# A change to a kernel

A Trainium2 kernel in raw Bass. Each change is traced through the code before it is run; then its result is given, and at the end why.

## The inputs

From the reference program:

~~~python
D_MODEL = 1024
BATCH = 1
SEQ = 256
DEPTH = 2
HEAD_DIM = 64
N_HEADS = D_MODEL // HEAD_DIM
MIX_WIDTH = N_HEADS * HEAD_DIM
N_MIXERS = 3
Q_BLOCK = 128
ROPE_THETA = 10000.0
EPS = 1e-6
NEG_INF = -1e30
BIG = 1e30
SCALE = HEAD_DIM ** -0.5
NSA_KV_HEADS = 4
NSA_CMP_LEN = 32
NSA_CMP_STRIDE = 16
NSA_SLC_LEN = 64
NSA_TOPK = 16
NSA_WINDOW = 512
NSA_Q_BLOCK = 64
A_IN = MIX_WIDTH + 6 * NSA_KV_HEADS * HEAD_DIM + 3 * N_HEADS + MIX_WIDTH
SWA_KV_HEADS = 2
SWA_WINDOW = 128
B_IN = MIX_WIDTH + 2 * SWA_KV_HEADS * HEAD_DIM + MIX_WIDTH
C_IN = 3 * MIX_WIDTH + N_HEADS + MIX_WIDTH
DEPTH_2 = 1
CHUNK = 64
N_META = 16
QBLK = 128
SB_HEADS = 8
SB_HEAD_DIM = D_MODEL // SB_HEADS
DF_HEADS = 8
DF_HEAD_DIM = D_MODEL // (2 * DF_HEADS)
SB_W = SB_HEADS * SB_HEAD_DIM
DF_QK_W = DF_HEADS * 2 * DF_HEAD_DIM
DF_V_W = DF_HEADS * 2 * DF_HEAD_DIM
IN_W = 3 * SB_W + 2 * DF_QK_W + DF_V_W
D_FF = -(-(8 * D_MODEL) // (3 * 256)) * 256
_drawn_inputs = setup_inputs
def setup_inputs(seed=0):
    out = dict(first_inputs(seed))
    for name, value in second_inputs(seed + 1).items():
        if name != "x":
            out[name + "_2"] = value
    return out
def setup_inputs(seed=0):
    import zlib
    import numpy as np
    out = dict(_drawn_inputs(seed))
    spreads = {}
    factors = {'norm_gains': 6.056,
     'a_q_gain': 8.0,
     'a_k_gain': 8.0,
     'a_cmp_pos': 3.177,
     'b_q_gain': 8.0,
     'b_k_gain': 8.0,
     'b_sinks': 64.0,
     'b_gate_2': 22.488,
     'lam_q1_2': 24.248,
     'subln_g_2': 71.064,
     'meta_2': 8.0,
     'norm_mix_g_2': 8.0,
     'w_gate_2': 4.451,
     'lam_k1_2': 7.657,
     'lam_q2_2': 8.0,
     'lam_k2_2': 8.0,
     'w_br_sb_2': 5.866,
     'norm_ffn_g_2': 8.0,
     'w_ffn_gate_2': 3.647,
     'w_ffn_up_2': 3.422,
     'w_ffn_down_2': 3.42}
    for name, (base, spread) in spreads.items():
        noise = np.random.default_rng([zlib.crc32(name.encode()), seed]).standard_normal(out[name].shape)
        drawn = base * np.exp(spread * noise) if base else spread * noise
        out[name] = jnp.asarray(drawn.astype(out[name].dtype))
    for name, factor in factors.items():
        out[name] = (out[name] * factor).astype(out[name].dtype)
    return out
~~~

## The kernel

This version passes the check below. Parts that the changes do not touch are left out, as marked.

~~~python
from contextlib import ExitStack
import numpy as np
import concourse.bass as bass
from concourse import mybir
F = mybir.dt.float32
R = mybir.dt.float32r
B16 = mybir.dt.bfloat16
I32 = mybir.dt.int32
ACT = mybir.ActivationFunctionType
ALU = mybir.AluOpType
X = mybir.AxisListType.X
P = 128
D = 1024
T = 256
KT = D // P
HD = 64
NH = 16
EPS = 1e-6
# ... lines 19 to 25 left out
RING = 4
SLOT = 1024
COL = (0, P + MP)
W_H = 2 * P + MP + P
KEYS = 2 * P + MP
C_ID, C_CB, C_CM, C_BM, C_IF, C_SM, C_END = 0, 128, 160, 192, 200, 232, 360
# ... lines 32 to 37 left out
    for tt in range(2):
# ... lines 39 to 59 left out
    first = {}
# ... lines 61 to 115 left out
def program(nc, io, out):
    chunks, first, NSUB = weight_plan(io)
    sub_of = []
    for n, (view, a, b, subs, how, s0) in enumerate(chunks):
        for j in range(subs):
            sub_of.append((n, j))
    with ExitStack() as ctx:
        def sb(name, shape, dt=F):
# ... lines 124 to 127 left out
        h_hi = sb("h_hi", [P, KT, W_H], R)
        h_lo = sb("h_lo", [P, KT, W_H], R)
        o1_hi = sb("o1_hi", [P, KT, T], R)
        o1_lo = sb("o1_lo", [P, KT, T], R)
        o2 = sb("o2", [P, 2, KT, T], R)
        o2_hi, o2_lo = o2[:, 0], o2[:, 1]
        ar = sb("ar", [P, 14848])
        xres = sb("xres", [P, 2, D])
        xn = sb("xn", [P, 2 * D])
        tmp = sb("tmp", [P, 1792])
# ... lines 138 to 140 left out
        id_slope = sb("id_slope", [P, 2, P], R)
        gb = sb("gb", [P, 6, HD])
        gcol = sb("gcol", [P, 56])
        sub_g = sb("sub_g", [P, P])
        small = sb("small", [P, 760])
        ps = [ctx.enter_context(nc.psum_tensor(f"bank{i}", [P, 512], F)) for i in range(8)]
        S = {}
# ... lines 148 to 162 left out
        ident = cst[:, C_ID:C_ID + P]
# ... lines 164 to 196 left out
        odf = ar[:, 4352:6400].rearrange("p (t n) -> p t n", t=2)
        merged = ar[:, 7424:9472].rearrange("p (a n) -> p a n", a=8)
# ... lines 199 to 217 left out
        r0, r1 = sm[:, 506:522], sm[:, 522:538]
# ... lines 219 to 221 left out
        osd = sm[:, 672:720]
# ... lines 223 to 226 left out
        vrep = tmp[0:64, 256:512].rearrange("p (g r c) -> p g r c", g=4, r=4)
        k2 = tmp[0:64, 512:576]
        k2s = tmp[0:64, 576:640]
        kcd = tmp[0:64, 640:768]
        w2 = tmp[0:64, 1536:1664].rearrange("p (k n) -> p k n", k=2)
        gain_row = tmp[:, 0:D]
        rstd_diag = tmp[:, D:D + T].rearrange("p (t n) -> p t n", t=2)
        def rawsub(s):
            n, j = sub_of[s]
            view, a, b, subs, how, s0 = chunks[n]
            t = raw[:, n % RAW, 0:a * b].rearrange("p (a b) -> p a b", a=a)
            if how == "rows":
                return t[:, j * a // subs:(j + 1) * a // subs, :], a // subs, b
            return t[:, :, j * b // subs:(j + 1) * b // subs], a, b // subs
# ... lines 241 to 246 stand in the diff
        block = ctx.enter_context(nc.Block())
        JOBS = (
            [(qt, hs, (0, 1)) for a in range(0, NH, 2) for qt, hs in ((1, (a,)), (1, (a + 1,)), (0, (a, a + 1)))],
# ... lines 250 to 252 left out
        JQ = (6, 3)
# ... lines 254 to 263 left out
        def _(sp):
# ... lines 265 to 270 left out
            def weights(n):
                view, a, b, subs, how, s0 = chunks[n]
# ... lines 273 to 290 left out
            sp.dma_start(sub_g[:, :], io["subln_g"].partition_broadcast(P)[:, 0]).then_inc(S["ld_misc"], 16)
# ... lines 292 to 313 left out
        def _(pe):
# ... lines 315 to 323 left out
            def tm_half(s, j, kt, xh_, xl_, banks, width=512, k_first=0, k_last=KT - 1):
                wh, wl = split(w_hi, s), split(w_lo, s)
                for i, (lh, ll) in enumerate(zip(xh_(kt), xl_(kt))):
                    last = three(ps[banks[i]][:, 0:width], lh, ll, wh[:, j, :], wl[:, j, :], kt == k_first, kt == k_last)
                return last
            def tm_panel(name_s, xh_, xl_, banks, width=512, rows=2):
                for q in range(KT // rows):
                    s = name_s + q
                    weights_ready(s)
                    for j in range(rows):
                        last = tm_half(s, j, rows * q + j, xh_, xl_, banks, width)
                    last.then_inc(S["sub_used"], 1)
# ... lines 336 to 345 left out
            hx = lambda t: lambda kt: [t[:, kt, COL[i]:COL[i] + P] for i in range(2)]
            hxm = lambda t: lambda kt: [t[:, kt, c:c + P] for c in (COL[0], COL[1], KEYS)]
            ox = lambda t: lambda kt: [t[:, kt, P * i:P * i + P] for i in range(2)]
# ... lines 349 to 361 left out
            def first_panel(name_s, xh_, xl_, banks, ready, base):
                for tt in range(2):
                    for q in range(4):
# ... lines 365 to 367 left out
                        if q % 2 == 0:
                            pe.wait_ge(S[ready], base + 2 * tt + q // 2 + 1)
# ... lines 370 to 375 left out
            def head_transposes(e0, base, srcs):
                for e, src in enumerate(srcs, e0):
                    if e >= 4:
                        pe.wait_ge(S["tq_dve"], base + e - 3)
# ... lines 380 to 391 left out
            def attention(phase, z0):
# ... lines 393 to 418 left out
                def pv(j):
                    qt, heads, brs = jobs[j]
                    quad = j // JQ[phase]
                    pe.wait_ge(S["pt_sb"], j0 + j + 1)
                    if j % JQ[phase] == 0 and quad >= 2:
                        pe.wait_ge(S["og_ready"], 4 * phase + quad - 1)
                    i = 0
                    for h in heads:
                        lo, c = 64 * (h % 2), T * (h // 2 % 2) + P * qt
                        g = h // KV[phase]
                        for br in brs:
                            for kt in range(qt + 1):
                                last = mm(ps[6 + quad % 2][lo:lo + 64, c:c + P], vv[br][:, kt, 64 * g:64 * g + 64],
                                          xn[:, 512 * (j % 2) + P * i:512 * (j % 2) + P * i + P],
# ... lines 433 to 435 left out
                for j in range(n + 3):
# ... lines 437 to 439 left out
                        z_tiles(phase, z0, 3 + j, 4 + j)
                    if 2 <= j <= n + 1:
# ... lines 442 to 455 stand in the diff
            pe.wait_ge(S["ld_rows"], 48)
            nc.tensor.transpose(ps[7][:, 0:56], rows_in, ident[0:56, 0:56]).then_inc(S["gcol_ps"], 1)
            tm_panel(first["a_q"] + 4, hx(h_hi), hx(h_lo), (2, 3))
            tm_panel(first["a_c"], hx(h_hi), hx(h_lo), (4, 5))
            pe.wait_ge(S["gcol_sb"], 1)
            tm_panel(first["a_s"], hx(h_hi), hx(h_lo), (6, 7))
            pe.wait_ge(S["rp_free"], 6)
            pe.wait_ge(S["rp_act"], 6)
            tm_panel(first["a_w"], hx(h_hi), hx(h_lo), (4, 5))
            tm_panel(first["a_gl"], hx(h_hi), hx(h_lo), (2, 3), width=48, rows=8)
# ... lines 466 to 495 left out
            nc.tensor.transpose(ps[3][:, 256:320], kcd, ident[0:64, 0:64]).then_inc(S["cm_ps3"], 1)
# ... lines 497 to 506 left out
            for j in range(4):
                last = nc.tensor.transpose(ps[3][:, P * j:P * j + P], pc[:, P * j:P * j + P], ident)
# ... lines 509 to 514 left out
                       pcT.rearrange("p (t h n) -> p t h n", t=2, h=2)[:, :, half, :], start=True, stop=True)
                if f % 2:
                    o.then_inc(S["cm_o"], 1)
# ... lines 518 to 524 stand in the diff
            pe.wait_ge(S["rp_free"], 12)
            tm_panel(first["b_kv"], hx(h_hi), hx(h_lo), (4, 5), width=256, rows=4)
            z_tiles(1, first["b_z"], 0, 2)
# ... lines 528 to 530 left out
            head_transposes(2, 12, q_tiles(1))
            z_tiles(1, first["b_z"], 2, 3)
            head_transposes(4, 12, k_tiles(2, 2))
# ... lines 534 to 540 stand in the diff
            last.then_inc(S["m_ps"], 1)
            pe.wait_ge(S["m_h"], 1)
            norm_transposes(2)
            for f in range(8):
                if f >= 4:
                    pe.wait_ge(S["fm_act"], f - 3)
                fm_tile(first["sq"] + f, hq(h_hi), hq(h_lo), ps[f % 4][:, 0:T], 2 if f == 0 else None)
            for f in range(8):
# ... lines 549 to 552 left out
                fm_tile(first["sk"] + f, hk(h_hi), hk(h_lo), ps[f % 4][:, 0:KEYS])
# ... lines 554 to 575 left out
            for quad in range(2):
                base = 12 * quad
                for hh in range(4):
                    h = 4 * quad + hh
                    b = ps[3 + hh % 2]
                    if hh >= 2:
                        pe.wait_ge(S["zb_sp"], 5 * quad + hh - 1)
# ... lines 583 to 591 left out
                for hh in range(4):
                    pe.wait_ge(S["zb_lo"], 5 * quad + hh + 1)
                    if hh >= 2:
                        pe.wait_ge(S["zb_la"], 5 * quad + hh - 1)
# ... lines 596 to 605 left out
                pe.wait_ge(S["zb_lo"], 5 * quad + 5)
# ... lines 607 to 614 left out
                pe.wait_ge(S["zb_a"], 5 * quad + 5)
                for hh in range(4):
                    h = 4 * quad + hh
                    pe.wait_ge(S["zb_am"], 4 * quad + hh + 1)
                    if hh >= 2:
                        pe.wait_ge(S["zb_olo"], 4 * quad + hh - 1)
# ... lines 621 to 634 left out
            def d_scores(u):
                h, c = u // 2, u % 2
                if c == 0:
                    pe.wait_ge(S["idsl"], h + 1)
# ... lines 639 to 646 left out
                mm(b[:, 160:448], dqT[lo:lo + 64, h, P:T], dkT[lo:lo + 64, h, 0:KEYS], start=False, stop=True).then_inc(S["d_ps"], 1)
            def d_transposes(h):
# ... lines 649 to 655 left out
                nc.tensor.transpose(ps[5][0:MP, P:T], w[:, 288:320], ident).then_inc(S["d_tr"], 1)
            def d_pv(h):
                pe.wait_ge(S["d_wt"], 2 * h + 2)
                if h >= 2:
                    pe.wait_ge(S["d_o"], h - 1)
# ... lines 661 to 677 left out
                    d_pv(h - 2)
            pe.wait_ge(S["gt_t"], 16)
            for f in range(8):
# ... lines 681 to 687 stand in the diff
                        k = 4 * half + j
                        last = nc.tensor.transpose(ps[4 + 2 * tt + half][:, P * j:P * j + P], odf[:, tt, P * k:P * k + P], ident)
                    last.then_inc(S["ot_ps"], 1)
            pe.wait_ge(S["ot_lo"], 12)
            for f in range(8):
                if f < 4:
                    pe.wait_ge(S["y_sb"], f + 5)
# ... lines 695 to 703 stand in the diff
            s = first["ffn"]
            def down(p, s):
                pe.wait_ge(S["f_lo"], p + 1)
# ... lines 707 to 727 left out
        def _(act):
            nxt = [0]
            A = nc.scalar.activation
            def split_hi_to(n):
                while nxt[0] < min(n, NSUB):
                    s = nxt[0]
                    c = sub_of[s][0]
                    act.wait_ge(S[f"raw{c % RAW}"], 16 * (c // RAW + 1))
                    if s >= RING:
                        act.wait_ge(S["sub_used"], s - RING + 1)
                    nc.scalar.copy(split(w_hi, s), rawsub(s)[0]).then_inc(S["hi_ready"], 1)
                    nxt[0] += 1
# ... lines 740 to 756 left out
            def head_item(done, bank, nq, v_dst, v_src, nth, free_need):
# ... lines 758 to 766 left out
                A(tmp[:, 1024:1024 + nq], ps[bank][:, 0:nq], ACT.Square).then_inc(S["rp_act"], 1)
            def q_hi(e, base, tt, half):
                act.wait_ge(S["tq_ps"], base + e + 1)
                b = tbank(e)[:, :].rearrange("p (a n) -> p a n", a=4)
                for u, (lo, inc) in enumerate(((0, "act"), (64, "tq_hi"))):
                    nc.scalar.copy(q_st[lo:lo + 64, 4 * half:4 * half + 4, u, P * tt:P * tt + P], b[lo:lo + 64]).then_inc(S[inc], 1)
            def key_hi(e, base, br, tt, groups):
                act.wait_ge(S["tq_ps"], base + e + 1)
# ... lines 775 to 820 left out
            s0 = first["a_q"]
            split_hi_to(s0 + 4)
            act.wait_ge(S["staged"], 1)
            A(tmp[:, 0:128], tmp[:, 128:256], ACT.Sin).then_inc(S["staged"], 1)
# ... lines 825 to 838 left out
            for tt in range(2):
                A(gate[:, tt].rearrange("p b h -> p (b h)"), ps[2 + tt][:, 0:48], ACT.Tanh, scale=0.5).then_inc(S["gl_t"], 1)
# ... lines 841 to 847 left out
            A(xg, xg, ACT.Tanh, scale=0.7978845608028654).then_inc(S["cm_t"], 1)
# ... lines 849 to 854 left out
            A(pc, pc, ACT.Exp).then_inc(S["cm_exp"], 1)
# ... lines 856 to 878 left out
            split_hi_to(first["b_out"] + RING)
            act.wait_ge(S["ld_meta"], 16)
            A(ar[0:META, D:2 * D], ar[0:META, 0:D], ACT.Square, accum_out=m_st[:, 0:1]).then_inc(S["m_sq"], 1)
            norm_stats(2, first["b_out"])
            split_hi_to(first["sq"] + RING)
            norm_hi(2)
            for f in range(8):
                split_hi_to(first["sq"] + f + RING)
                act.wait_ge(S["sub_used"], first["sq"] + f + 1)
                A(sqT[:, f, :], ps[f % 4][:, 0:T], ACT.Copy, scale=float(P) ** -0.5).then_inc(S["fm_act"], 1)
            split_hi_to(first["sv"] + RING)
            for j in range(2):
                split_hi_to(first["sv"] + 4 * j + 4 + RING - 1)
# ... lines 892 to 920 stand in the diff
                    w = 384 if hh < 4 else T
                    A(xn[:, 384 * hh:384 * hh + w], xn[:, 384 * hh:384 * hh + w], ACT.Exp).then_inc(S["zb_a"], 1)
                for hh in range(4):
                    split_hi_to(base + 8 + hh + RING - 1)
                    act.wait_ge(S["zb_o"], 4 * quad + hh + 1)
                    nc.scalar.copy(o1_hi[:, 4 * quad + hh, :], ps[3 + hh % 2][:, 0:T]).then_inc(S["zb_ohi"], 1)
# ... lines 927 to 932 stand in the diff
                if u >= 4:
                    act.wait_ge(S["d_tr"], h - 1)
                b = ps[2 + c]
                t = tmp[:, 896 * (h % 2) + 448 * c:896 * (h % 2) + 448 * c + 448]
                A(t[:, 0:160], b[:, 0:160], ACT.Exp, bias=nmax[:, 2 * u:2 * u + 1], accum_out=sums[:, 2 * u:2 * u + 1]).then_inc(S["act"], 1)
                A(t[:, 160:448], b[:, 160:448], ACT.Exp, bias=nmax[:, 2 * u + 1:2 * u + 2], accum_out=sums[:, 2 * u + 1:2 * u + 2]).then_inc(S["d_p"], 1)
                split_hi_to(first["gate"] + u + RING)
                act.wait_ge(S["sub_used"], first["gate"] + u + 1)
# ... lines 941 to 952 stand in the diff
            s = first["ffn"]
            a_hi = o2_hi[:, :, :].rearrange("p a n -> p (a n)")
            for p in range(FFP):
                split_hi_to(s + 2 + RING)
# ... lines 957 to 959 left out
                A(ffa[:, p % 2, :], ps[p % 2][:, :], ACT.Tanh, scale=0.5).then_inc(S["f_t"], 1)
                split_hi_to(s + 3 + RING)
# ... lines 962 to 964 left out
                nc.scalar.copy(a_hi[:, 512 * (p % 2):512 * (p % 2) + 512], ffa[:, 2 + p % 2, :]).then_inc(S["f_hi"], 1)
                s += 4 if p == 0 else 6
            split_hi_to(NSUB)
            for tt in range(2):
                act.wait_ge(S["x_new"], 14 + 2 * tt)
                A(xn[:, D * tt:D * tt + D], xres[:, tt, :], ACT.Square, accum_out=osd[:, 46 + tt:47 + tt]).then_inc(S["fin_sq"], 1)
        @block.vector
        def _(dve):
# ... lines 973 to 975 left out
            def link(ins):
                chain[0] += 1
                ins.then_inc(S["dve"], 1)
                dve.wait_ge(S["dve"], chain[0])
            def split_lo_to(n):
                while nxt[0] < min(n, NSUB):
# ... lines 982 to 985 left out
                    V.tensor_tensor(split(w_lo, s), rawsub(s)[0], split(w_hi, s).bitcast(F), ALU.subtract).then_inc(S["lo_ready"], 1)
                    nxt[0] += 1
            def norm_lo(n):
                for i in range(4):
# ... lines 990 to 992 left out
                    V.tensor_tensor(h_lo[:, 4 * half:4 * half + 4, c:c + P], ps[4 + i][:, :].rearrange("p (a n) -> p a n", a=4),
                                    h_hi[:, 4 * half:4 * half + 4, c:c + P].bitcast(F), ALU.subtract).then_inc(S["n_lo"], 1)
            def norm_gain(n, half, tt):
                dve.wait_ge(S[f"ld_gain{n}"], 16)
                a = 512 * half
                V.tensor_tensor(xn[:, D * tt + a:D * tt + a + 512], xres[:, tt, a:a + 512], gain_row[:, a:a + 512], ALU.mult).then_inc(S["n_xn"], 1)
            def rope_item(i, done_act, bank, heads, tab, tt, out, norm_i):
                w = heads * HD
                dve.wait_ge(S["rp_act"], done_act)
                if norm_i is not None:
                    link(V.tensor_reduce(rp_ss[:, 0:heads], tmp[:, 1024:1024 + w].rearrange("p (h d) -> p h d", d=HD), X, ALU.add))
                    V.tensor_scalar(rp_va[:, 0:heads], rp_ss[:, 0:heads], 1.0 / HD, EPS, ALU.mult, ALU.add).then_inc(S["rp_sum"], 1)
# ... lines 1005 to 1008 left out
                V.tensor_tensor(t1, b, bc(C, [P, heads, HD], 1), ALU.mult).then_inc(S["dve"], 1)
                V.tensor_tensor(t2[:, :, 0:32], b[:, :, 32:64], bc(Sn[:, 0:32], [P, heads, 32], 1), ALU.mult).then_inc(S["dve"], 1)
                V.tensor_tensor(t2[:, :, 32:64], b[:, :, 0:32], bc(Sn[:, 32:64], [P, heads, 32], 1), ALU.mult).then_inc(S["rp_free"], 1)
# ... lines 1012 to 1014 left out
                if norm_i is None:
                    V.tensor_tensor(out, bc(t1, [P, heads, 2, HD], 2), bc(t2, [P, heads, 2, HD], 2), ALU.add).then_inc(S["rp_out"], 1)
# ... lines 1017 to 1023 left out
                else:
                    V.tensor_tensor(out, t1, bc(rp_rs[:, 0:heads], [P, heads, HD], 2), ALU.mult).then_inc(S["rp_out"], 1)
# ... lines 1026 to 1035 left out
            def q_lo(e, base, hi_at, tt, half):
                dve.wait_ge(S["tq_hi"], hi_at + 1)
                b = tbank(e)[:, :].rearrange("p (a n) -> p a n", a=4)
                for u, (lo, to) in enumerate(((0, 64), (64, 0))):
                    dst = q_st[to:to + 64, 4 * half:4 * half + 4, u, P * tt:P * tt + P]
                    hi_ = q_st[lo:lo + 64, 4 * half:4 * half + 4, u, P * tt:P * tt + P]
                    V.tensor_tensor(dst, b[lo:lo + 64], hi_.bitcast(F), ALU.subtract).then_inc(S["tq_dve" if u else "dve"], 1)
# ... lines 1043 to 1052 left out
            def attention(phase, z0):
# ... lines 1054 to 1067 left out
                def weigh(j):
                    qt, heads, brs = jobs[j]
                    nb, c = 4 // (qt + 1), VROWS * (j % 8)
                    dve.wait_ge(S["p_exp"], j0 + j + 1)
                    f, sm_ = facs[:, c:c + nb], sums[:, c:c + nb]
                    if phase:
                        link(V.tensor_tensor(f, facs[:, 32 + c:32 + c + nb], sm_, ALU.add))
                        link(V.reciprocal(f, f))
                    else:
                        h = heads[0]
                        link(V.reciprocal(f, sm_))
                        fv = f.rearrange("p (h b) -> p h b", b=2)
                        link(V.tensor_tensor(fv, fv, gate[:, qt, 1:3, h:h + nb // 2].rearrange("p b h -> p h b"), ALU.mult))
                    t = tmp[:, 512 * (j % 3):512 * (j % 3) + 512].rearrange("p (r n) -> p r n", r=nb)
                    V.tensor_tensor(t, t, bc(f, [P, nb, P * (qt + 1)], 2), ALU.mult).then_inc(S["p_ready"], 1)
# ... lines 1083 to 1091 left out
                def low(q):
                    dve.wait_ge(S["ot_hi"], 4 * phase + q + 1)
                    for f in (2 * q, 2 * q + 1):
                        v = lambda t: t[:, f, 0:2 * COL[1]].rearrange("p (a b) -> p a b", b=COL[1])[:, :, 0:P]
                        V.tensor_tensor(v(h_lo), og[:, f, :].rearrange("p (a b) -> p a b", b=P), v(h_hi).bitcast(F), ALU.subtract)\
# ... lines 1097 to 1109 stand in the diff
                            dve.wait_ge(S["z_free"], 8 * phase + 8)
                        take(q)
                    q = quad_at(phase, j - 1)
                    if q is not None:
                        low(q)
            def out_lo(phase, th, tl):
                for i in range(4):
                    tt, half = i // 2, i % 2
                    dve.wait_ge(S["ot_hi"], 4 * phase + i + 1)
                    V.tensor_tensor(tl[:, 4 * half:4 * half + 4, P * tt:P * tt + P], ps[4 + i][:, :].rearrange("p (a n) -> p a n", a=4),
                                    th[:, 4 * half:4 * half + 4, P * tt:P * tt + P].bitcast(F), ALU.subtract).then_inc(S["ot_lo"], 1)
            def residual(n, s0):
                for panel in range(2):
                    split_lo_to(s0 + 4 * panel + 4 + RING - 1)
                    dve.wait_ge(S["sub_used"], s0 + 4 * panel + 4)
# ... lines 1125 to 1296 left out
            V.tensor_scalar(m_st[:, 1:2], m_st[:, 0:1], 1.0 / D, EPS, ALU.mult, ALU.add).then_inc(S["m_var"], 1)
# ... lines 1298 to 1328 left out
            def take_dqkv(n):
                while fill[0] < n:
                    i = fill[0]
                    if i < 16:
                        split_lo_to(first["dq"] + i + RING)
                        dve.wait_ge(S["sub_used"], first["dq"] + i + 1)
                        if i < 8:
                            V.tensor_scalar(dqT[:, i, :], ps[i % 2][:, 0:T], HD ** -0.5, None, ALU.mult).then_inc(S["fm_dve"], 1)
                        else:
                            V.tensor_copy(dkT[:, i - 8, :], ps[i % 2][:, 0:KEYS]).then_inc(S["fm_dve"], 1)
                    else:
                        split_lo_to(first["dq"] + i + RING)
                        if i % 4 == 3:
                            j = (i - 16) // 4
                            dve.wait_ge(S["sub_used"], first["dq"] + i + 1)
                            for k in range(3):
                                V.tensor_copy(dv[:, k, 512 * j:512 * j + 512], ps[k][:, :]).then_inc(S["dv_free"], 1)
                    fill[0] += 1
            sp_hi = o2_hi[:, :, :].rearrange("p a n -> p (a n)")
            sp_lo = o2_lo[:, :, :].rearrange("p a n -> p (a n)")
            dve.wait_ge(S["fm_dve"], 8)
            for quad in range(2):
                base = 12 * quad
                def sp_low(hh):
                    w = 384 if hh < 4 else T
                    dve.wait_ge(S["zb_hi"], 5 * quad + hh + 1)
                    V.tensor_tensor(sp_lo[:, 384 * hh:384 * hh + w], tmp[:, 768 + 384 * (hh % 2):768 + 384 * (hh % 2) + w],
                                    sp_hi[:, 384 * hh:384 * hh + w].bitcast(F), ALU.subtract).then_inc(S["zb_lo"], 1)
# ... lines 1357 to 1365 stand in the diff
                    if hh >= 2:
                        dve.wait_ge(S["zb_lo"], 5 * quad + hh - 1)
                    V.scalar_tensor_tensor(out=spt, in0=b[:, 0:w], scalar=0.0, in1=l, op0=ALU.max, op1=ALU.add).then_inc(S["zb_sp"], 1)
                    dve.wait_ge(S["zb_sp"], 5 * quad + hh + 1)
# ... lines 1370 to 1376 stand in the diff
                        sp_low(hh - 1)
                sp_low(4)
                dve.wait_ge(S["dve"], chain[0])
                for hh in range(5):
                    w = 384 if hh < 4 else T
                    b = ps[6 + hh % 2] if hh < 4 else ps[5]
                    take_dqkv(base + 4 + min(hh, 3))
                    dve.wait_ge(S["zb_r"], 5 * quad + hh + 1)
                    V.tensor_tensor(xn[:, 384 * hh:384 * hh + w], xn[:, 384 * hh:384 * hh + w], b[:, 0:w], ALU.add).then_inc(S["zb_la"], 1)
                for hh in range(4):
                    take_dqkv(base + 8 + hh)
                    dve.wait_ge(S["zb_ohi"], 4 * quad + hh + 1)
                    V.tensor_tensor(o1_lo[:, 4 * quad + hh, :], ps[3 + hh % 2][:, 0:T], o1_hi[:, 4 * quad + hh, :].bitcast(F), ALU.subtract)\
                        .then_inc(S["zb_olo"], 1)
            take_dqkv(24)
            pr = tmp[:, 0:P].rearrange("p (i d) -> p i d", i=2)
            lv = lamv.rearrange("p (a b) d -> p a b d", b=2)
            dve.wait_ge(S["zb_lo"], 10)
            dve.wait_ge(S["zb_abs"], 30)
            link(V.tensor_tensor(pr, lv[:, :, 0], lv[:, :, 1], ALU.mult))
            V.tensor_reduce(lam[:, 0:2], pr, X, ALU.add).then_inc(S["lam"], 1)
            dve.wait_ge(S["lam"], 2)
            link(V.tensor_tensor(lam[:, 4:5], lam[:, 3:4], lam[:, 2:3], ALU.subtract))
            link(V.tensor_scalar(lam[:, 5:6], lam[:, 4:5], -0.2, None, ALU.add))
            def d_max(u):
                dve.wait_ge(S["d_ps"], u + 1)
                b = ps[2 + u % 2]
# ... lines 1404 to 1409 stand in the diff
                    d_max(2 * h)
                    split_lo_to(first["gate"] + 2 * h + 3)
# ... lines 1412 to 1414 left out
                    t0 = tmp[:, 896 * (h % 2):896 * (h % 2) + 448]
                    t1 = tmp[:, 896 * (h % 2) + 448:896 * (h % 2) + 896]
# ... lines 1417 to 1426 left out
                if 1 <= h <= 8:
# ... lines 1428 to 1431 left out
                    V.tensor_copy(xn[:, 640 * (v % 2):640 * (v % 2) + 384], ps[4][:, 0:384]).then_inc(S["d_wt"], 1)
                    V.tensor_copy(xn[0:MP, 640 * (v % 2) + 384:640 * (v % 2) + 640], ps[5][0:MP, 0:T]).then_inc(S["d_wt"], 1)
                if h >= 2:
# ... lines 1435 to 1451 stand in the diff
                if f == 0:
                    dve.wait_ge(S["gt_t"], 16)
# ... lines 1454 to 1469 stand in the diff
            s = first["ffn"]
            a_hi = o2_hi[:, :, :].rearrange("p a n -> p (a n)")
            a_lo = o2_lo[:, :, :].rearrange("p a n -> p (a n)")
            for p in range(FFP):
# ... lines 1474 to 1484 left out
                V.tensor_tensor(a_lo[:, 512 * (p % 2):512 * (p % 2) + 512], ffa[:, 2 + p % 2, :], a_hi[:, 512 * (p % 2):512 * (p % 2) + 512].bitcast(F),
                                ALU.subtract).then_inc(S["f_lo"], 1)
# ... lines 1487 to 1493 left out
            for tt in range(2):
                dve.wait_ge(S["fin_sq"], tt + 1)
                V.tensor_scalar(osd[:, 32 + tt:33 + tt], osd[:, 46 + tt:47 + tt], 1.0 / D, EPS, ALU.mult, ALU.add).then_inc(S["fin_var"], 1)
# ... lines 1497 to 1502 left out
        def _(pool):
            G = nc.gpsimd
            def rstd(dst, var, wait, count, done):
                pool.wait_ge(S[wait], count)
                n = var.shape[-1]
                G.tensor_tensor(dst, var, mhalf[0:var.shape[0], 0:n], ALU.pow).then_inc(S[done], 1)
            def norm_rstd(n):
                for tt in range(2):
                    pool.wait_ge(S["n_sq"], 4 * n + tt + 3)
                    c = 2 * n + tt
                    G.tensor_scalar(st_var[:, c:c + 1], st_ss[:, n, tt, 0:1], st_ss[:, n, tt, 1:2], D * EPS, ALU.add, ALU.add).then_inc(S["n_ss"], 1)
                    pool.wait_ge(S["n_ss"], c + 1)
                    G.tensor_tensor(st_rs[:, c:c + 1], st_var[:, c:c + 1], mhalf[:, 0:1], ALU.pow).then_inc(S["n_rstd"], 1)
# ... lines 1516 to 1518 left out
                    G.tensor_scalar(rstd_diag[:, tt, :], ident, st_rs[:, c:c + 1], float(D) ** 0.5, ALU.mult, ALU.mult).then_inc(S["n_diag"], 1)
            def load_gain(n, row, wait, count):
                pool.wait_ge(S[wait], count)
                G.dma_start(gain_row, row.partition_broadcast(P)[:, 0]).then_inc(S[f"ld_gain{n}"], 16)
# ... lines 1523 to 1525 left out
            for t in (h_hi, h_lo):
                for c, n in ((P, MP), (KEYS, P)):
                    G.memset(t[:, :, c:c + n].bitcast(F), 0.0).then_inc(S["m_zero"], 1)
            pool.wait_ge(S["ld_stage"], 16)
            G.tensor_copy(cbf[:, P:3 * P], ar[:, 0:2 * P]).then_inc(S["conv"], 1)
            G.tensor_copy(crr[:, :], ar[:, G_TRI:G_END]).then_inc(S["conv"], 1)
            G.tensor_copy(cbf[:, 0:P], ident).then_inc(S["ident_ready"], 1)
# ... lines 1533 to 1538 left out
            for i in range(6):
                w = 8 if i < 4 else 2
                rstd(rp_rs[:, 0:w], rp_va[:, 0:w], "rp_sum", 9 + i, "rp_rstd")
            load_gain(2, io["norm_mix_g"], "pv", 36)
            rstd(m_st[:, 2:3], m_st[:, 1:2], "m_var", 1, "m_rstd")
            norm_rstd(2)
            for quad in range(2):
                for hh in range(4):
                    pool.wait_ge(S["zb_a"], 5 * quad + hh + 1)
                    a = xn[:, 384 * hh:384 * hh + 384]
                    G.tensor_tensor(a[:, 0:P], a[:, 0:P], cst[:, C_SM:C_SM + P], ALU.mult).then_inc(S["m_zero"], 1)
                    G.tensor_tensor(a[:, T:384], a[:, T:384], cst[:, C_SM:C_SM + P], ALU.mult).then_inc(S["zb_am"], 1)
            G.tensor_scalar(hbias, gcol[:, 8:24], 0.5, None, ALU.mult).then_inc(S["gl_free"], 1)
# ... lines 1552 to 1562 stand in the diff
                rstd(osd[:, 34 + tt:35 + tt], osd[:, 32 + tt:33 + tt], "fin_var", tt + 1, "fin_rstd")
_INS = {
    "x": "x", "positions": "positions", "norm_gains": "norm_gains", "a_w_in": "a_w_in", "a_q_gain": "a_q_gain", "a_k_gain": "a_k_gain",
# ... lines 1566 to 1593 left out
~~~

## The check

Each version is built for the chip and then run in the instruction-level simulator with its race detector on. The run must end, and the outputs must be finite and agree with the reference within bounds. A version can fail by a data race, a semaphore race, a deadlock, NaN or inf, wrong values, a read of memory that it has not written, or a refusal by the build. The simulator fills memory that was never written with NaN and refuses most reads of bytes that still belong to an earlier tile.

## Change 1, to the kernel above

~~~diff
--- before.py
+++ after.py
@@ -241,6 +241,9 @@
         def split(ring, s):
             _, a, b = rawsub(s)
             return ring[:, s % RING, 0:a * b].rearrange("p (a b) -> p a b", a=a)
+        def zb_log(hh):
+            return tmp[:, 384 * (hh % 2):384 * (hh % 2) + 384] if hh < 4 else tmp[:, 1536:1792]
+        ZB_LN = (5, 6, 13, 14, 15)
         def bc(ap, shape, at):
             return ap.unsqueeze(at).broadcast_to(shape)
         ctx.enter_context(nc.allow_low_precision(reason="float32r halves of exact splits"))
@@ -442,14 +445,15 @@
                         transposes(j - 2)
                     if j >= 3:
                         pv(j - 3)
-            def out_projection(phase, s0):
+            def out_projection(ready, base, step, s0, x, hi_lo):
+                th, tl = hi_lo
                 for q in range(4):
-                    pe.wait_ge(S["ot_lo"], 4 * phase + q + 1)
+                    pe.wait_ge(S[ready], base + step * (q + 1))
                     weights_ready(s0 + q)
                     for j in range(2):
-                        last = tm_half(s0 + q, j, 2 * q + j, hx(h_hi), hx(h_lo), (0, 1))
+                        last = tm_half(s0 + q, j, 2 * q + j, x(th), x(tl), (0, 1))
                     last.then_inc(S["sub_used"], 1)
-                tm_panel(s0 + 4, hx(h_hi), hx(h_lo), (2, 3))
+                tm_panel(s0 + 4, x(th), x(tl), (2, 3))
             pe.wait_ge(S["ld_cst"], 16)
             norm_transposes(0)
             first_panel(first["a_q"], hx(h_hi), hx(h_lo), (0, 1), "n_lo", 0)
@@ -518,7 +522,7 @@
             pe.wait_ge(S["cm_oacc"], 4)
             attention(0, za)
             pe.wait_ge(S["z_free"], 8)
-            out_projection(0, first["a_out"])
+            out_projection("ot_lo", 0, 1, first["a_out"], hx, (h_hi, h_lo))
             norm_transposes(1)
             first_panel(first["b_q"], hx(h_hi), hx(h_lo), (0, 1), "n_lo", 4)
             tm_panel(first["b_q"] + 4, hx(h_hi), hx(h_lo), (2, 3))
@@ -534,7 +538,7 @@
             pe.wait_ge(S["tq_dve"], 18)
             attention(1, first["b_z"])
             pe.wait_ge(S["z_free"], 16)
-            out_projection(1, first["b_out"])
+            out_projection("ot_lo", 4, 1, first["b_out"], hx, (h_hi, h_lo))
             pe.wait_ge(S["m_n"], 1)
             for k in range(KT):
                 last = nc.tensor.transpose(ps[4][:, META * k:META * k + META], ar[0:META, P * k:P * k + P], ident[0:META, 0:META])
@@ -681,7 +685,7 @@
                 if f >= 4:
                     pe.wait_ge(S["y_sb"], f - 3)
                 fm_tile(first["br_sb"] + f, om(o1_hi), om(o1_lo), ps[f % 4][:, 0:T])
-            pe.wait_ge(S["odn"], 2)
+            pe.wait_ge(S["odn"], 16)
             for tt in range(2):
                 for half in range(2):
                     for j in range(4):
@@ -695,9 +699,8 @@
                 else:
                     pe.wait_ge(S["y_df"], f - 3)
                 fm_tile(first["br_df"] + f, om(o2_hi), om(o2_lo), ps[f % 4][:, 0:T])
-            pe.wait_ge(S["mg_lo"], 8)
-            tm_panel(first["c_out"], ox(o1_hi), ox(o1_lo), (0, 1))
-            tm_panel(first["c_out"] + 4, ox(o1_hi), ox(o1_lo), (2, 3))
+            pe.wait_ge(S["y_df"], 6)
+            out_projection("mg_lo", 0, 2, first["c_out"], ox, (o1_hi, o1_lo))
             norm_transposes(3)
             a_hi = o2_hi[:, :, :].rearrange("p a n -> p (a n)").rearrange("p (i f n) -> p i f n", i=4, f=2)
             a_lo = o2_lo[:, :, :].rearrange("p a n -> p (a n)").rearrange("p (i f n) -> p i f n", i=4, f=2)
@@ -892,29 +895,35 @@
                 act.wait_ge(S["sub_used"], first["sv"] + 4 * j + 4)
                 for i in range(3):
                     nc.scalar.copy(sv[:, i, 512 * j:512 * j + 512], ps[(4, 0)[j] + i][:, :]).then_inc(S["sv_free"], 1)
+            def softplus_hi(quad, g):
+                act.wait_ge(S["zb_free"], 5 * quad + g + 1)
+                w = 384 if g < 4 else T
+                nc.scalar.copy(o2_hi[:, :, :].rearrange("p a n -> p (a n)")[:, 384 * g:384 * g + w],
+                               tmp[:, 768 + 384 * (g % 2):768 + 384 * (g % 2) + w]).then_inc(S["zb_hi"], 1)
             for quad in range(2):
                 base = first["dq"] + 12 * quad
-                for hh in range(6):
-                    if hh < 5:
+                n = 15 * quad
+                for group in ((0, 1), (2, 3, 4)):
+                    for hh in group:
                         split_hi_to(base + min(hh, 3) + RING - 1)
                         act.wait_ge(S["zb_ps"], 5 * quad + hh + 1)
-                        if hh >= 2 or quad:
-                            act.wait_ge(S["zb_sp"], 5 * quad + max(hh - 1, 0))
-                        w = 384 if hh < 4 else T
+                        if hh in (2, 3) or quad:
+                            act.wait_ge(S["zb_sp"], 5 * quad + (hh - 1 if hh in (2, 3) else 0))
+                        l = zb_log(hh)
                         b = ps[3 + hh % 2] if hh < 4 else ps[5]
-                        l = tmp[:, 384 * (hh % 2):384 * (hh % 2) + w]
-                        n = 15 * quad + 3 * hh
-                        A(l, b[:, 0:w], ACT.Abs).then_inc(S["zb_abs"], 1)
-                        act.wait_ge(S["zb_abs"], n + 1)
+                        A(l, b[:, 0:l.shape[-1]], ACT.Abs).then_inc(S["zb_abs"], 1)
+                        n += 1
+                        act.wait_ge(S["zb_abs"], n)
                         A(l, l, ACT.Exp, scale=-1.0).then_inc(S["zb_abs"], 1)
-                        act.wait_ge(S["zb_abs"], n + 2)
-                        A(l, l, ACT.Ln, bias=1.0).then_inc(S["zb_abs"], 1)
-                    if hh >= 1:
-                        g = hh - 1
-                        act.wait_ge(S["zb_free"], 5 * quad + g + 1)
-                        w = 384 if g < 4 else T
-                        nc.scalar.copy(o2_hi[:, :, :].rearrange("p a n -> p (a n)")[:, 384 * g:384 * g + w],
-                                       tmp[:, 768 + 384 * (g % 2):768 + 384 * (g % 2) + w]).then_inc(S["zb_hi"], 1)
+                        n += 1
+                        if hh in (2, 3):
+                            softplus_hi(quad, hh - 2)
+                    act.wait_ge(S["zb_abs"], n)
+                    for hh in group:
+                        A(zb_log(hh), zb_log(hh), ACT.Ln, bias=1.0).then_inc(S["zb_abs"], 1)
+                        n += 1
+                for hh in range(2, 5):
+                    softplus_hi(quad, hh)
                 for hh in range(5):
                     split_hi_to(base + 4 + min(hh, 4) + RING - 1)
                     act.wait_ge(S["zb_la"], 5 * quad + hh + 1)
@@ -927,6 +936,13 @@
             split_hi_to(first["gate"] + RING - 1)
             act.wait_ge(S["lam"], 1)
             A(lam[:, 2:4], lam[:, 0:2], ACT.Exp).then_inc(S["lam"], 1)
+            def df_squares(h):
+                act.wait_ge(S["d_o"], h + 1)
+                for tt in range(2):
+                    n = 2 * h + tt
+                    if n:
+                        act.wait_ge(S["odn_sq"], n)
+                    A(xn[:, 1280:1280 + P], odf[:, tt, P * h:P * h + P], ACT.Square, accum_out=osd[:, n:n + 1]).then_inc(S["odn_sq"], 1)
             for u in range(16):
                 h, c = u // 2, u % 2
                 act.wait_ge(S["d_max"], u + 1)
@@ -941,12 +957,19 @@
                 if u == 0:
                     act.wait_ge(S["pool"], 1)
                 A(gth[:, u, :], ps[u % 2][:, 0:T], ACT.Tanh, scale=0.5, bias=hbias[:, u:u + 1]).then_inc(S["gt_t"], 1)
+                if c == 1 and h >= 3:
+                    df_squares(h - 3)
+            split_hi_to(first["br_sb"] + RING - 1)
+            for h in range(5, 8):
+                df_squares(h)
             split_hi_to(first["br_sb"] + 7 + RING)
             out_hi(o2_hi)
-            for f in range(8):
-                split_hi_to(first["br_df"] + f + RING)
-                act.wait_ge(S["y_df"], f + 1)
-                nc.scalar.copy(o1_hi[:, f, :], merged[:, f, :]).then_inc(S["mg_hi"], 1)
+            for f in range(9):
+                if f < 8:
+                    split_hi_to(first["br_df"] + f + RING)
+                if f >= 1:
+                    act.wait_ge(S["y_df"], f)
+                    nc.scalar.copy(o1_hi[:, f - 1, :], merged[:, f - 1, :]).then_inc(S["mg_hi"], 1)
             norm_stats(3, first["c_out"])
             split_hi_to(first["ffn"] + RING)
             norm_hi(3)
@@ -1097,13 +1120,13 @@
                             .then_inc(S["ot_lo" if f % 2 else "dve"], 1)
                     chain[0] += 1
                 for j in range(n + 5):
-                    if 1 <= j <= n:
-                        weigh(j - 1)
                     split_lo_to(z0 + z_done(phase, j) + RING)
                     if phase and 1 <= j <= 5:
                         z_gate(phase, 2 + j)
                     if j < n:
                         maxima(j)
+                    if 1 <= j <= n:
+                        weigh(j - 1)
                     q = quad_at(phase, j)
                     if q is not None:
                         if q == 0:
@@ -1357,9 +1380,11 @@
                 for hh in range(5):
                     w = 384 if hh < 4 else T
                     b = ps[3 + hh % 2] if hh < 4 else ps[5]
-                    l = tmp[:, 384 * (hh % 2):384 * (hh % 2) + w]
+                    l = zb_log(hh)
                     spt = tmp[:, 768 + 384 * (hh % 2):768 + 384 * (hh % 2) + w]
-                    dve.wait_ge(S["zb_abs"], 15 * quad + 3 * hh + 3)
+                    if hh < 4:
+                        take_dqkv(base + hh)
+                    dve.wait_ge(S["zb_abs"], 15 * quad + ZB_LN[hh])
                     V.scalar_tensor_tensor(out=xn[:, 384 * hh:384 * hh + w], in0=b[:, 0:w], scalar=0.0, in1=l, op0=ALU.min, op1=ALU.subtract)\
                         .then_inc(S["dve"], 1)
                     chain[0] += 1
@@ -1370,7 +1395,6 @@
                     if hh < 4:
                         link(V.tensor_tensor(spt[:, 0:P], spt[:, 0:P], cst[:, C_SM:C_SM + P], ALU.mult))
                         V.tensor_tensor(spt[:, T:384], spt[:, T:384], cst[:, C_SM:C_SM + P], ALU.mult).then_inc(S["zb_free"], 1)
-                        take_dqkv(base + hh)
                     else:
                         V.tensor_scalar(spt, spt, 1.0, None, ALU.mult).then_inc(S["zb_free"], 1)
                     if hh >= 1:
@@ -1404,6 +1428,16 @@
                 V.tensor_reduce(nmax[:, 2 * u:2 * u + 1], b[:, 0:160], X, ALU.max, negate=True).then_inc(S["dve"], 1)
                 chain[0] += 1
                 V.tensor_reduce(nmax[:, 2 * u + 1:2 * u + 2], b[:, 160:448], X, ALU.max, negate=True).then_inc(S["d_max"], 1)
+            def df_variance(h):
+                dve.wait_ge(S["odn_sq"], 2 * h + 2)
+                V.tensor_scalar(osd[:, 16 + 2 * h:18 + 2 * h], osd[:, 2 * h:2 * h + 2], 1.0 / P, EPS, ALU.mult, ALU.add).then_inc(S["odn_var"], 1)
+            def df_scale(h):
+                dve.wait_ge(S["odn_rstd"], h + 1)
+                for tt in range(2):
+                    o = odf[:, tt, P * h:P * h + P]
+                    V.scalar_tensor_tensor(out=o, in0=o, scalar=r1[:, 2 * h + tt:2 * h + tt + 1], in1=sub_g[:, :], op0=ALU.mult, op1=ALU.mult)\
+                        .then_inc(S["odn"], 1)
+            dve.wait_ge(S["pool"], 1)
             for h in range(10):
                 if h < 8:
                     split_lo_to(first["gate"] + 2 * h + 2)
@@ -1435,17 +1469,16 @@
                     v = h - 2
                     dve.wait_ge(S["d_pv"], v + 1)
                     V.tensor_copy(odf[:, :, P * v:P * v + P], ps[6 + v % 2][:, 0:T].rearrange("p (t n) -> p t n", t=2)).then_inc(S["d_o"], 1)
-            dve.wait_ge(S["d_o"], 8)
-            sqb = xn[:, :].rearrange("p (h d) -> p h d", d=P)
-            ov = odf.rearrange("p t (h d) -> p (t h) d", d=P)
+                if h >= 4:
+                    df_variance(h - 4)
+                if h >= 5:
+                    df_scale(h - 5)
             split_lo_to(first["br_sb"] + RING - 1)
-            link(V.tensor_tensor(sqb, ov, ov, ALU.mult))
-            link(V.tensor_reduce(osd[:, 0:16], sqb, X, ALU.add))
-            V.tensor_scalar(osd[:, 16:32], osd[:, 0:16], 1.0 / P, EPS, ALU.mult, ALU.add).then_inc(S["odn_var"], 1)
-            dve.wait_ge(S["odn_rstd"], 1)
-            link(V.tensor_tensor(ov, ov, bc(r1[:, 0:16], [P, 16, P], 2), ALU.mult))
-            dve.wait_ge(S["pool"], 1)
-            V.tensor_tensor(ov, ov, bc(sub_g[:, :], [P, 16, P], 1), ALU.mult).then_inc(S["odn"], 2)
+            df_variance(6)
+            df_scale(5)
+            df_variance(7)
+            df_scale(6)
+            df_scale(7)
             for f in range(8):
                 split_lo_to(first["br_sb"] + f + RING)
                 dve.wait_ge(S["sub_used"], first["br_sb"] + f + 1)
@@ -1454,16 +1487,16 @@
                 V.scalar_tensor_tensor(out=merged[:, f, :], in0=gth[:, f, :], scalar=1.0, in1=ps[f % 4][:, 0:T], op0=ALU.add, op1=ALU.mult)\
                     .then_inc(S["y_sb"], 1)
             out_lo(2, o2_hi, o2_lo)
-            for f in range(9):
+            for f in range(10):
                 if f < 8:
                     split_lo_to(first["br_df"] + f + RING)
                     dve.wait_ge(S["sub_used"], first["br_df"] + f + 1)
                     t = tmp[:, 1280 + T * (f % 2):1280 + T * (f % 2) + T]
                     link(V.scalar_tensor_tensor(out=t, in0=gth[:, 8 + f, :], scalar=1.0, in1=ps[f % 4][:, 0:T], op0=ALU.add, op1=ALU.mult))
                     V.tensor_tensor(merged[:, f, :], merged[:, f, :], t, ALU.add).then_inc(S["y_df"], 1)
-                if f >= 1:
-                    dve.wait_ge(S["mg_hi"], f)
-                    V.tensor_tensor(o1_lo[:, f - 1, :], merged[:, f - 1, :], o1_hi[:, f - 1, :].bitcast(F), ALU.subtract).then_inc(S["mg_lo"], 1)
+                if f >= 2:
+                    dve.wait_ge(S["mg_hi"], f - 1)
+                    V.tensor_tensor(o1_lo[:, f - 2, :], merged[:, f - 2, :], o1_hi[:, f - 2, :].bitcast(F), ALU.subtract).then_inc(S["mg_lo"], 1)
             residual(3, first["c_out"])
             split_lo_to(first["ffn"] + RING)
             norm_lo(3)
@@ -1552,11 +1585,13 @@
             pool.wait_ge(S["ld_misc"], 96)
             pool.wait_ge(S["gl_free"], 1)
             G.tensor_scalar(sub_g[:, :], sub_g[:, :], 0.8, None, ALU.mult).then_inc(S["pool"], 1)
-            for h in range(8):
-                if h >= 2:
-                    pool.wait_ge(S["d_ps"], 2 * (h - 1))
-                G.tensor_scalar(id_slope[:, h % 2, :], ident, -(2.0 ** -(h + 1)), None, ALU.mult).then_inc(S["idsl"], 1)
-            rstd(r1[:, 0:16], osd[:, 16:32], "odn_var", 1, "odn_rstd")
+            for h in range(12):
+                if h < 8:
+                    if h >= 2:
+                        pool.wait_ge(S["d_ps"], 2 * (h - 1))
+                    G.tensor_scalar(id_slope[:, h % 2, :], ident, -(2.0 ** -(h + 1)), None, ALU.mult).then_inc(S["idsl"], 1)
+                if h >= 4:
+                    rstd(r1[:, 2 * h - 8:2 * h - 6], osd[:, 2 * h + 8:2 * h + 10], "odn_var", h - 3, "odn_rstd")
             load_gain(3, io["norm_ffn_g"], "d_tr", 8)
             norm_rstd(3)
             for tt in range(2):
~~~

### Trace

1. Hunks in order.
   - `zb_log` puts tiles 0..3 in `tmp[0:768]` and tile 4 in `tmp[1536:1792]`; `ZB_LN` is a table of `zb_abs` counts.
   - PE `out_projection` takes semaphore, base, step, operand view and halves. Three calls, the third for `c_out` on `mg_lo`, after a new `y_df` 6 wait.
   - PE waits `odn` 16 instead of 2.
   - ACT softplus loop grouped (0,1),(2,3,4), with `softplus_hi` moved.
   - ACT `df_squares`: scratch `xn[1280:1408]`, `osd[0:16]`, `odn_sq`.
   - ACT `mg_hi` copy lags one tile.
   - DVE attention: `weigh(j - 1)` now follows `maxima(j)`.
   - DVE softplus: `zb_log`, `ZB_LN`, and `take_dqkv(base + hh)` moved ahead of the wait.
   - DVE `df_variance`, `df_scale`, and a `pool` wait before the loop.
   - DVE `mg_lo` lags two tiles.
   - Pool: the slope loop runs to 12 and carries eight small `rstd` calls.

2. `ZB_LN`. Quad 0: Abs0=1, Exp0=2, Abs1=3, Exp1=4, Ln0=5, Ln1=6. Second group: 7,8 for tile 2, 9,10 for tile 3, 11,12 for tile 4, Ln 13,14,15. That is (5,6,13,14,15). Quad 1 starts at n=15, ends at 30, and `dve.wait_ge(S["zb_abs"], 30)` matches. The Ln calls follow a wait on 4 or 12, so same-engine reads of Exp results are covered.

3. Are the log slots overwritten early? Tile 2 reuses slot 0 after `zb_sp` 5*quad+1, tile 3 reuses slot 1 after 5*quad+2. Quad 1 tiles 0, 1 and 4 wait for `zb_sp` 5. Both DVE reads of `l` are at or before that increment. `spt` occupies 768..1536, so 1536..1792 is disjoint, and 1792 is the width of `tmp`. In the later phase `t` reaches 1792, but ACT has by then waited `zb_free` 10, which follows the last read. Closed.

4. Does the grouping deadlock? Ln0 now needs score tile 1, which uses the second bank (`ps[4]`) and no `zb_sp` wait in quad 0; PE waits only from `hh >= 2`. DVE tile 0 posts `zb_sp` 1, PE writes tile 2, ACT runs Abs and Exp 2 and `softplus_hi(0)` on `zb_free` 1. DVE tile 1 posts `zb_sp` 2 and `zb_free` 2 before `sp_low(0)` waits `zb_hi` 1. PE tile 3 needs `zb_sp` 2; ACT then does `softplus_hi(1)`. Tile 4 sits in `ps[5]`. DVE tile 2 waits for 13, needing tiles 3 and 4 from PE.

5. Can PE be stuck in the dq fills before tile 4? Fill i uses `ps[i%2]`, so fill 3 needs tile 1 drained. The moved `take_dqkv(base + 2)` drains 0 and 1 before the wait on 13, and splits low halves through dq+4. ACT's `split_hi_to` at hh=1 has covered dq+3. At hh=3 ACT's split of dq+5 needs `sub_used` dq+2, which is fill 1. The fill schedule in lines 583 to 591 is left out; nothing printed contradicts one fill per tile. In quad 1 `take_dqkv(12)` needs sub 11, work belonging to quad 0's last stage.

6. `spt` reuse: tile 2 waits `zb_lo` 1, posted by `sp_low(0)` after `zb_hi` 1, so both readers are finished. Tile 3 needs `zb_lo` 2, fed by `softplus_hi(1)`. `softplus_hi(2..4)` after the Lns need `zb_free` 3,4,5. DVE's `sp_low(2)` during tile 3 waits `zb_hi` 3, which needs only `zb_free` 3. No cycle.

7. Attention order. `weigh(j-1)` needs only `p_exp` of job j-1, from `maxima(j-1)`. Could `maxima(j)` need `weigh(j-1)` through PE? PE iteration j-1 performs `transposes(j-3)` and `pv(j-4)`; `weigh(j-3)` ran in DVE iteration j-2. The weight slots are `j % 3` and `j % 8`, distinct for j and j-1. The bodies of `maxima` and of the ACT loop are left out. At j=n, `weigh(n-1)` still runs, before `take`.

8. `out_projection`. Phase 0 counts 1..4 and phase 1 counts 5..8, as before. For `c_out`, q waits `mg_lo` 2(q+1) and reads kt 2q and 2q+1: 2, 4, 6, 8. Are banks 0 and 1 free? Their last tiles are f=4 and 5, and `y_df` 6 means both were consumed. Banks 2 and 3 (f=6,7) are written only after `mg_lo` 8, hence after `y_df` 8. PE in 0,1 while DVE reads 2,3 respects the bank rule of the Trainium skill's PSUM page.

9. Merge lags. ACT iteration f copies tile f-1 after `y_df` f, for tiles 0..7. DVE iteration f writes low tile f-2 after `mg_hi` f-1, for f=2..9, tiles 0..7. ACT's split at f needs tile f-1 consumed by PE, which is independent of the delayed copy. `c_out` subs 0..2 are split by f=7. DVE's split in `residual` reaches subs 3..6 after all `mg_lo`, with sub 6 requiring q=0..2, which can run. `o1_hi` is overwritten only after a br_df tile, behind all br_sb reads on PE.

10. Differential norm indices. ACT writes `osd[2h+tt]`; variance reads `osd[2h:2h+2]` into `osd[16+2h:18+2h]`. Pool h=4 reads `osd[16:18]` into `r1[0:2]` on `odn_var` 1; h=11 reads `osd[30:32]` into `r1[14:16]` on 8. `df_scale` uses column 2h+tt. `odn` reaches 8*2=16. The final-norm columns 32 and up are not touched.

11. Scratch. `d_wt` copies cover `xn[0:1280]`, so 1280..1408 is disjoint. Its earlier PE readers precede `d_o` 1. Each Square waits `odn_sq` n for the previous one. Later `norm_gain` writes by DVE follow `odn_sq` 16. The in-place scale of `odf` follows `odn_rstd`, hence `odn_var`, hence the Squares; the DVE copy that made `odf` is covered through `d_o`. `sub_g` is covered by `pool` 1, which Pool posts before any slope.

12. Does Pool starve PE of slopes? Slope 5 (`idsl` 6) now waits behind `odn_var` 1, posted at the end of DVE h=4. That iteration needs scores of head 4 and `d_pv(2)`, plus `odn_sq` 2. ACT posts the latter after u=7, on `d_o` 1 from DVE h=2. With PE running head h scores then `d_pv(h - 2)`, head 5 is not needed. DVE h=5 then finds head 5 scores, since the first `rstd` needs nothing further. Middle trip: slope 7 needs `odn_var` 3, posted at the end of h=6. The exact PE order in 661 to 677 is left out.

13. Tail. DVE h=9 waits `odn_sq` 12, from ACT's `df_squares(5)` after its loop, on `d_o` 6 from h=7. ACT's split before it needs only the gate tiles. Then variance 6, scale 5, variance 7, scales 6 and 7 each find their producers. `load_gain(3)` comes after `odn_var` 8, when no head still uses `tmp[0:1024]`.

14. `odn_sq` is a new semaphore name and the table in lines 148 to 162 is left out, so its existence stays undecided. No printed line creates or denies it.

15. Weighing: every count, slot and bank that can be formed closes. The riskiest new access is PE's write of banks 0 and 1 in the early `c_out` projection, closed by `pe.wait_ge(S["y_df"], 6)`. The riskiest wait is Pool's `odn_var` inside the slope loop, closed by `df_variance(h - 4)` preceding head h+1's scores. The remaining doubt lies in omitted lines. The forecast is a pass.

Verdict before the run: it passes the check (chance of passing: 85 in 100).

### Result

The version passed the check.

## Why change 1 passed

A near version failed with a data race:

~~~text
PsumBankConflict: PSUM bank conflict (core 0): PE WRITE(bank1) and the earlier DVE READ(bank1) both use PSUM bank 1, partitions 0-31, and nothing orders them: the earlier instruction is DVE instruction #862 and engine PE is only synchronized with DVE instructions through #861.
[cut]
~~~

From that version to this one:

~~~diff
--- before.py
+++ after.py
@@ -700,4 +700,5 @@
                     pe.wait_ge(S["y_df"], f - 3)
                 fm_tile(first["br_df"] + f, om(o2_hi), om(o2_lo), ps[f % 4][:, 0:T])
+            pe.wait_ge(S["y_df"], 6)
             out_projection("mg_lo", 0, 2, first["c_out"], ox, (o1_hi, o1_lo))
             norm_transposes(3)
~~~

The easiest break is the early start of the `c_out` projection. The old code held it behind `pe.wait_ge(S["mg_lo"], 8)`. Now q = 0 waits only for `mg_lo` 2. With the new two-tile lag DVE posts that in iteration f = 3, after `y_df` 4. The PE loop's own last wait is also `y_df` 4. Banks 0 and 1 were last filled by tiles f = 4 and f = 5, whose DVE reads end at `y_df` 5 and 6. So `pe.wait_ge(S["y_df"], 6)` is what frees both.

The near version lacks only that line and fails with PE WRITE(bank1) against DVE READ(bank1). #862 is likely the f = 5 `scalar_tensor_tensor` on `ps[f % 4]`, and #861 likely the low split just before it. `split_lo_to(first["br_df"] + f + RING)` at f = 5 reaches the sub after `br_df`'s eight, which is `c_out`'s first if the plan places it next. Then `weights_ready(s0)` orders PE behind tile 4's read of bank 0 but not tile 5's read of bank 1.

Banks 2 and 3 wait for `mg_lo` 8, posted after `y_df` 8. The rule on overlapping bank access comes from the message and the Trainium skill's PSUM page.

On a chip. No chip run of this version is shown, and a pass in the simulator leaves that open.

The trace in hindsight. The forecast was right. Step 8 decided it: it names f = 4 and 5 as the last users of banks 0 and 1, and `y_df` 6 as the wait that frees them. The near version's bank 1 conflict confirms that risk. 

Step 5 rested on the unseen fill schedule, step 7 on the unseen body of `maxima` and the ACT loop, and step 12 on the partly unseen PE order. Step 14 left open whether `odn_sq` is declared. The pass settles in the simulator that the semaphore exists and that these orders neither deadlock nor race.

To carry over. When a consumer's start is moved from the last count of a semaphore to an early one, recount which PSUM banks it writes and require a wait that covers the last read of each bank, since the early data count may be posted before that read.
